# A change to a kernel

A Trainium2 kernel in Tile. Each change is traced through the code before it is run; then its result is given, and at the end why.

## The inputs

From the reference program:

~~~python
D_MODEL = 1024
BATCH = 1
SEQ = 1024
DEPTH = 1
DEC_BATCH = 1
DEC_SEQ = 64
PAST_LEN = 512
CHUNK = 64
Q_BLOCK = 128
NORM_EPS = 1e-6
SSM_D_INNER = 2 * D_MODEL
SSM_HEAD_DIM = 64
SSM_HEADS = SSM_D_INNER // SSM_HEAD_DIM
SSM_GROUPS = 4
SSM_HEADS_PER_GROUP = SSM_HEADS // SSM_GROUPS
SSM_D_STATE = 128
SSM_CONV = 4
SSM_CONV_DIM = SSM_D_INNER + 2 * SSM_GROUPS * SSM_D_STATE
DT_MIN = 1e-3
DT_MAX = 1e-1
ATT_HEADS = 8
ATT_HEAD_DIM = 64
ATT_QK_WIDTH = 2 * ATT_HEADS * ATT_HEAD_DIM
ATT_V_WIDTH = ATT_HEADS * 2 * ATT_HEAD_DIM
ROPE_THETA = 500000.0
ROT_DIM = ATT_HEAD_DIM // 4
D_FF = 2816
FFN_CONV = 3
IN_SIZES = (SSM_D_INNER, SSM_CONV_DIM, SSM_HEADS, ATT_QK_WIDTH, ATT_QK_WIDTH, ATT_V_WIDTH, D_MODEL, D_MODEL)
IN_WIDTH = sum(IN_SIZES)
kernel_name = "hybrid_ssd_diffattn_convffn_stream_step"
~~~

The reference program's inputs, by name, type and shape:

~~~text
x_prompt: float32 [1, 1024, 1024]
x_sample: float32 [1, 64, 1024]
cache_k: float32 [1, 1, 512, 16, 64]
cache_v: float32 [1, 1, 512, 8, 128]
state_ssm: float32 [1, 1, 32, 64, 128]
state_ssm_conv: float32 [1, 1, 3, 3072]
state_ffn_conv: float32 [1, 1, 2, 2816]
norm_mix_w: float32 [1, 1024]
w_in: float32 [1, 1024, 10272]
ssm_conv_w: float32 [1, 4, 3072]
ssm_conv_b: float32 [1, 3072]
ssm_dt_bias: float32 [1, 32]
ssm_a_log: float32 [1, 32]
ssm_d: float32 [1, 32]
ssm_norm_w: float32 [1, 2048]
q_norm_w: float32 [1, 64]
k_norm_w: float32 [1, 64]
lambda_q1: float32 [1, 64]
lambda_k1: float32 [1, 64]
lambda_q2: float32 [1, 64]
lambda_k2: float32 [1, 64]
subln_w: float32 [1, 128]
w_branch_ssm: float32 [1, 2048, 1024]
w_branch_attn: float32 [1, 1024, 1024]
w_out: float32 [1, 1024, 1024]
norm_ffn_w: float32 [1, 1024]
w_up: float32 [1, 1024, 5632]
ffn_conv_w: float32 [1, 3, 2816]
ffn_conv_b: float32 [1, 2816]
w_down: float32 [1, 2816, 1024]
~~~

## The kernel

This version passes the check below. Parts that the changes do not touch are left out, as marked.

~~~python
import math
from itertools import chain
from contextlib import ExitStack
import concourse.bass as bass
import concourse.tile as tile
from concourse import mybir
from concourse._compat import with_exitstack
F32 = mybir.dt.float32
R32 = mybir.dt.float32r
AF = mybir.ActivationFunctionType
ALU = mybir.AluOpType
AX = mybir.AxisListType
PSUM = bass.MemoryType.PSUM
DRAM = bass.MemoryType.DRAM
P = 128
D = 1024
KT = D // P
TP, TS = 1024, 64
T = TP + TS
PAST = 512
WIDE = ((0, 384), (384, 384), (768, 320))
HT = T // 2
# ... lines 23 to 33 left out
ORD = (0, 1, 5, 2, 3, 4, 6)
QW = T // 4
ROWS = dict(fa=4, fb=4, fu=4, fs=2, fp=3, fh=2)
PARTS = ("b11", "t2", "b21", "t3", "t1", "t4", "b22")
FPADW = 2 + TP + 2 + TS
# ... lines 39 to 51 left out
DEEP = 2
PROBS = 5
RAW = 6
IN_ROWS = dict(fs=2, fu=2, fp=4, fc=3, fx=2, ss=2)
ZS = 3
AHEAD_IN = 100
AHEAD = 100
ZR = 3
# ... lines 60 to 66 stand in the diff
         + [("z", i) for i in range(ZS)] + [x for i in range(ZS) for x in (*(("c", 4 * i + j) for j in range(4)), ("z", ZS + i))])
O_MIX, O_FFN, O_CW, O_CB, O_SN, O_D = 0, 8, 16, 112, 136, 152
O_QN, O_KN, O_FW, O_FB, O_CS = 168, 176, 184, 250, 272
O_FS, O_DTB, O_AL, O_SUB, O_LAM = 344, 388, 420, 452, 580
N_PRM = 836
@with_exitstack
def hybrid_layer(ctx: ExitStack, tc: tile.TileContext, xT, xt, prm, cst, rope, wvd, win, wbs, wba, wout, wup, wdn,
                 ckT, cv, st0, yT, kT, v, ssm, conv, ffn):
    nc = tc.nc
    V, S, G, PE = nc.vector, nc.scalar, nc.gpsimd, nc.tensor
    act = S.activation
    load = nc.sync.dma_start
    dram = ctx.enter_context(tc.tile_pool(name="dram", bufs=1, space=DRAM))
    cp = ctx.enter_context(tc.tile_pool(name="cp", bufs=1))
    def scratch(name, shape, dt=F32):
        return dram.tile(shape, dt, name=name, tag=name)
    q_st, k_st = (scratch(n, [2 * D, T]) for n in ("q_st", "k_st"))
    q_r, k_r = (scratch(n, [D, T]) for n in ("q_r", "k_r"))
    c_st = scratch("c_st", [2 * D, PAST])
    p_sc = {n: scratch(f"p_{n}", [4 * P, HT]) for n in ("t3", "t1", "t4", "b22", "b12")}
    m_sc, n_sc = scratch("m_sc", [D, T]), scratch("n_sc", [D, T])
    x_sc = scratch("x_sc", [3 * D, T])
    o_sc, y_sc = scratch("o_sc", [2 * D, T]), scratch("y_sc", [3 * D, T])
    z_sc, g_sc = scratch("z_sc", [2 * D, T]), scratch("g_sc", [2 * D, T])
    a_sc = scratch("a_sc", [9, 32, P])
    r_sc = scratch("r_sc", [9, P])
    h_sc = scratch("h_sc", [DFF, T])
    t_sc = scratch("t_sc", [DFF, T])
    par = cp.tile([P, N_PRM], F32, name="par")
    con = cp.tile([P, 4 * P], F32, name="con")
    ident, ones, tri, blk = (con[:, i * P : (i + 1) * P] for i in range(4))
    eps_t = cp.tile([P, 1], F32, name="eps_t")
    V.memset(eps_t, EPS)
    def col(o):
        return par[:, o : o + 1]
    pm = ctx.enter_context(tc.tile_pool(name="pm", bufs=2, space=PSUM))
    more, at_bank = (None, 0), 0
    def acc(w):
        nonlocal at_bank
        pool, n = more
        at_bank = (at_bank + 1) % (n + 2)
        pool, tag = (pool, "mx") if at_bank < n else (pm, "mm")
        t = pool.tile([P, 512], F32, name=tag, tag=tag)
        return t[:, :w]
    wp = tc.alloc_tile_pool(name="wp", bufs=1, side="right")
    extra, turn, ahead, quick = None, 0, AHEAD_IN, QUICK
    def weight_tiles(k, m, pool=None):
        nonlocal turn
# ... lines 115 to 117 left out
        w = p.tile([P, WMAX], F32, name="w_f", tag="w_f", bufs=b)
        hi = p.tile([P, WMAX], R32, name="w_hi", tag="w_hi", bufs=b)
# ... lines 120 to 128 left out
    def product(ps, terms):
        n = len(terms)
        for i, (a_hi, a_lo, b_hi, b_lo) in enumerate(terms):
            PE.matmul(ps, a_hi, b_hi, start=i == 0, stop=False)
            PE.matmul(ps, a_hi, b_lo, start=False, stop=False)
            PE.matmul(ps, a_lo, b_hi, start=False, stop=i == n - 1)
    def product_over(ps, w_hi, w_lo, rows_of):
        product(ps, [(w_hi[:, k], w_lo[:, k], *rows_of[k]) for k in range(KT)])
    def project(block, evac):
        w_hi, w_lo = weights(block, KT, P)
        for (c, w), rows_of in zip(CH, plain):
            ps = acc(w)
# ... lines 141 to 144 left out
    def units_of(name, s, at=None):
# ... lines 146 to 149 left out
    def branch(stage, side, src, wts, gates, adds, out, step=1):
        def next_to(m, c, w):
            tiles = []
            for d, r0 in ([(g_sc, gates)] if gates is not None else []) + [(d, 0) for d in adds]:
                t = side()[:, :w]
                load(out=t, in_=d[r0 + P * m : r0 + P * (m + 1), c : c + w])
                tiles.append(t)
# ... lines 157 to 161 left out
        for i, (c, w) in enumerate(CH):
            tiles = {(f"b{h + 1}{i // 2 + 1}", i % 2): units_of(f"b{h + 1}{i // 2 + 1}", i % 2) for h in range(2)}
            parts.append(k_rows(tiles, i // 2, i % 2))
            for k in range(0, KT, step):
                if stage is None:
                    for u, t in enumerate(tiles[f"b{k // 4 + 1}{i // 2 + 1}", i % 2]):
# ... lines 168 to 175 left out
        for ms in TURNS:
            wt = [weights(wts[m], KT, P) for m in ms]
            for (c, w), rows_of in zip(CH, parts):
                for m, (w_hi, w_lo) in zip(ms, wt):
                    beside = ready.pop((m, c)) if (m, c) in ready else next_to(m, c, w)
                    if gates == 0:
                        seen["tanh"] = act(beside[0], beside[0], AF.Tanh, scale=0.5)
                    to = beside[0] if beside else side()[:, :w]
                    ps = acc(w)
                    product_over(ps, w_hi, w_lo, rows_of)
                    with tc.high_priority(ahead):
                        if not beside:
# ... lines 188 to 190 left out
                        else:
                            V.tensor_tensor(out=beside[1], in0=beside[1], in1=ps, op=ALU.add)
                    if adds:
                        V.scalar_tensor_tensor(to, to, 1.0, beside[1], ALU.add, ALU.mult)
                        V.tensor_tensor(out=to, in0=to, in1=beside[2], op=ALU.add)
# ... lines 196 to 199 left out
    def run(gen):
        for _ in gen:
            pass
    def rstd_of(pool, out, mean, w, tag, scale=1.0, top=384, t=None):
        t = t or [pool.tile([P, top], F32, name=f"{tag}{i}", tag=f"{tag}{i}") for i in range(2)]
        u, r = (x[: out.shape[0], :w] for x in t)
        act(u, mean, AF.Ln, bias=eps_t[: out.shape[0]], scale=scale)
        act(r, u, AF.Exp, scale=-0.5)
        act(u, r, AF.Square, scale=math.sqrt(0.5 * scale))
        V.scalar_tensor_tensor(u, mean, EPS / scale, u, ALU.add, ALU.mult)
        V.scalar_tensor_tensor(out, u, -1.5, r, ALU.add, ALU.mult)
    dq = tc.alloc_tile_pool(name="dq", bufs=1)
    nacum, decs = (dq.tile([P, 9, 32], F32, name=n) for n in ("nacum", "decs"))
    dtt = dq.tile([P, 2, 9, 32], F32, name="dtt")
    dt_tok, dtw = dtt[:, 0], dtt[:, 1]
# ... lines 215 to 220 left out
    ps1 = None
    psv = tc.alloc_tile_pool(name="psv", bufs=6, space=PSUM)
    more = psv, 6
    def stat(w):
        t = ps1.tile([P, 512], F32, name="st", tag="st")
        return t[:, :w]
    nx = tc.alloc_tile_pool(name="nx", bufs=1, side="right")
    st = tc.alloc_tile_pool(name="st", bufs=1, side="right")
# ... lines 229 to 232 left out
    with tc.high_priority(QUICK):
        load(out=par[:, :O_CW], in_=prm[:, :O_CW])
        V.tensor_scalar_mul(par[:, :O_CW], par[:, :O_CW], -1.0)
    load(out=par[:, O_DTB:O_AL], in_=prm[:, O_DTB:O_AL])
    def plain_rows():
        c = 0
        for x, w in enumerate(NORM):
# ... lines 240 to 244 left out
            for k in range(KT):
                hi, lo = (t[:, k, c % 384 : c % 384 + w] for t in xn[c // 384])
                act(hi, xc[:, k, :w], AF.Copy, scale=col(O_MIX + k))
# ... lines 248 to 253 left out
    def token_roots():
        V.memset(rtok, 1.0)
        for a, b in ROOTS:
            for i in range(a, b):
                n = min(P, T - i * P)
# ... lines 259 to 263 left out
    def staged(name):
        return st.tile([P, 384], F32, name=name, tag="zr", bufs=ZR)
    def values(f, w2, dt=None):
        m = 256 if dt is None else 272
        for i in range(9):
            n = min(P, T - i * P)
            ps = acc(m)[:n]
# ... lines 271 to 273 left out
            with tc.high_priority(quick or ahead):
                act(vo[:n], ps[:, :256], AF.Copy, scale=rtok[:n, i : i + 1])
                if dt is not None:
                    V.scalar_tensor_tensor(dt[:n, i, 16 * f : 16 * f + 16], ps[:, 256:], rtok[:n, i : i + 1],
                                           par[:n, O_DTB + 16 * f : O_DTB + 16 * f + 16], ALU.mult, ALU.add)
            load(out=v[P * i : P * i + n, 256 * f : 256 * (f + 1)], in_=vo[:n])
            yield
    V.memset(dtw[TS:, 8], 0.0)
    more_rows, roots = plain_rows(), token_roots()
    w2 = [weight_tiles(4, 272) for u in range(2)]
    with tc.high_priority(QUICK):
        for u, by in enumerate((1, 2)):
            next(more_rows)
            for k in range(0, 4, by):
                load(out=w2[u][0][:, k : k + by], in_=wvd[u].rearrange("p (k m) -> p k m", k=4)[:, k : k + by])
        for u, by in enumerate((1, 2)):
            w, hi, lo = w2[u]
            for k in range(0, 4, by):
                for _ in range(by):
                    next(more_rows)
                S.copy(hi[:, k : k + by], w[:, k : k + by])
                V.tensor_tensor(out=lo[:, k : k + by], in0=w[:, k : k + by], in1=hi[:, k : k + by], op=ALU.subtract)
    next(roots)
    by_k = lambda sets: [[t[:, k] for t in s[-2:]] for s in sets for k in range(4)]
    two = [values(0, by_k(w2), dtw)]
    ahead = QUICK
    next(two[0])
    ahead = AHEAD_IN
    with tc.high_priority(SOON):
        next(more_rows)
    next(roots)
    for _ in range(LEAD):
        next(two[0])
    two.append(values(1, by_k([weights(wvd[2 + u], 4, 272, p) for u, p in enumerate((extra, first))]), dtw))
    next(two[1])
    run(more_rows)
    run(roots)
    for i in range(8):
        for u in two:
            next(u, None)
        if i == 3:
            load(out=con, in_=cst)
            for a, b in ((O_CW, O_DTB), (O_AL, N_PRM)):
                load(out=par[:, a:b], in_=prm[:, a:b])
            for a, b, by in ((O_SN, O_SN + 4 * ZS, -1.0), (O_SN + 4 * ZS, O_D, -0.5), (O_QN, O_FW, -1.0)):
                V.tensor_scalar_mul(par[:, a:b], par[:, a:b], by)
    for u in two:
        run(u)
    quick = None
    psv.release()
    ps1 = s1.enter_context(tc.tile_pool(name="ps1", bufs=1, space=PSUM))
    more = s1.enter_context(tc.tile_pool(name="psx", bufs=5, space=PSUM)), 5
    first.release()
    extra.release()
    st.release()
    nx.release()
    extra = None
    un1 = tc.alloc_tile_pool(name="xq", bufs=1, side="right")
    st = tc.alloc_tile_pool(name="st", bufs=1, side="right")
    raw = tc.alloc_tile_pool(name="raw", bufs=1, side="right")
    un2 = None
    ps = stat(P)
    PE.matmul(ps[:9], rtok, ident, start=True, stop=True)
    S.copy(rt, ps[:9])
    load(out=r_sc, in_=rt)
    load(out=rrow, in_=r_sc.rearrange("a b -> (a b)")[:T].unsqueeze(0).to_broadcast([P, T]))
    w2 = [weights(win[B_V + u], 4, 256) for u in range(2)]
    third = values(2, by_k(w2))
# ... lines 342 to 344 left out
        w = wp.tile([P, WMAX], F32, name="w_f", tag="w_f", bufs=2)[:, :1024]
# ... lines 346 to 351 left out
    fourth = values(3, w3)
# ... lines 353 to 355 left out
        V.tensor_tensor(out=lo, in0=src, in1=hi, op=ALU.subtract)
# ... lines 357 to 361 left out
    for s in range(2):
        parts["t2", s] = units_of("t2", s, "b12")
    def raw_row(name):
        return raw.tile([P, T], F32, name=name, tag="raw", bufs=RAW)
    def rooted(k):
        x = [raw_row("xr") for _ in range(2)]
# ... lines 368 to 371 left out
        t, u = raw_row("xt1"), raw_row("xt3")
        (b11, b12), (b21, b22), (t1, t2), (t3, t4) = ((y[:, :HT], y[:, HT:]) for y in (*x, t, u))
# ... lines 374 to 377 left out
        V.tensor_tensor(out=t1, in0=b12, in1=b11, op=ALU.subtract)
        put("b21", b21)
        yield
        V.tensor_tensor(out=t2, in0=b22, in1=t1, op=ALU.subtract)
        V.tensor_tensor(out=t3, in0=b22, in1=b12, op=ALU.subtract)
        V.tensor_tensor(out=t4, in0=b21, in1=t2, op=ALU.subtract)
        put("t2", t2)
# ... lines 385 to 436 stand in the diff
    ahead = AHEAD
    raw.release()
    st.release()
    rr.release()
# ... lines 441 to 443 left out
    rows_r = tc.alloc_tile_pool(name="rg", bufs=1, side="right")
    def row(tag, name, dt=F32):
        if tag == "fa":
            return rows_l.tile([P, KT * P], dt, name=name, tag=tag, bufs=4)
        w = {"fp": HT + 6, "fc": HT + 3, "ss": T, "fs": 4 * P}.get(tag, HT)
        return rows_r.tile([P, w], dt, name=name, tag=tag, bufs=IN_ROWS[tag])
    def couple(t, n=2):
        return t[:, : n * QW].rearrange("p (a t) -> p a t", a=n)
    def left_parts(blocks, early=None, by=G, order=(0, 1, 2, 3)):
        a = []
        for src in blocks:
            w = wp.tile([P, WMAX], F32, name="w_f", tag="w_f", bufs=2)
# ... lines 456 to 459 left out
        s1, s2 = (row("fs", x)[:, :n] for x in ("ws1", "ws2"))
        by.tensor_tensor(out=s1, in0=q21, in1=q22, op=ALU.add)
        by.tensor_tensor(out=s2, in0=s1, in1=q11, op=ALU.subtract)
        def own(src):
            t = row("fa", "wh", R32)
# ... lines 465 to 467 left out
        def shared():
            t = [wp.tile([P, WMAX], R32, name=x, tag=x, bufs=2) for x in ("w_hi", "w_lo")]
            for i, src in enumerate((s1, q22)):
# ... lines 471 to 486 left out
        by.tensor_tensor(out=s2, in0=q12, in1=s2, op=ALU.subtract)
        hi, lo = (wp.tile([P, WMAX], R32, name=x, tag=x, bufs=2)[:, :n] for x in ("w_hi", "w_lo"))
        split(hi, lo, s2)
        yield 6, (hi, lo)
    def more_left(f):
        x = next(coming, None)
# ... lines 493 to 496 left out
    seen = {}
# ... lines 498 to 505 left out
    def load_part(n, at=None):
# ... lines 507 to 510 left out
    def in_pair(n):
        kind, j = INPUT[n]
        u1, u2 = row("fx" if n == 1 else "fu", "u1"), row("fu", "u2")
        banks, out = {}, {}
        def pile(key, p, s, start):
            if start:
                banks[key, s] = acc(W2[s])
            ps, w, b = banks[key, s], left[n][p], parts[PARTS[p], s]
# ... lines 519 to 526 stand in the diff
                out[r, c] = row("fp", "pre")
            a, w = O2[s], W2[s]
            if kind != "c":
                return [(out[r, c][:, a : a + w], slice(0, w))]
            if c == 0 or s == 0:
                return [(out[r, c][:, 3 + a : 3 + a + w], slice(0, w))]
            m = TP - HT - a
            return [(out[r, c][:, 3 + a : 3 + a + m], slice(0, m)), (out[r, c][:, 6 + a + m : 6 + a + w], slice(m, w))]
        def conv(r, c):
            f, pre, m = 2 * j + r, out[r, c], TP - HT
# ... lines 537 to 539 left out
            else:
                G.tensor_copy(pre[:, 0:3], out[r, 0][:, HT : HT + 3])
                G.tensor_copy(pre[:, m + 3 : m + 6], par[:, O_CS + 3 * f : O_CS + 3 * f + 3])
# ... lines 543 to 545 left out
            cc = row("fc", "cc")
            act(cc[:, :n], pre[:, :n], AF.Identity, bias=col(O_CB + f), scale=cw(0))
# ... lines 548 to 552 left out
            else:
                load(out=x_sc[P * f : P * (f + 1), HT:TP], in_=cc[:, :m])
                load(out=x_sc[P * f : P * (f + 1), TP:], in_=cc[:, m + 3 : HT + 3])
        def done(r, c):
            cs = slice(HT * c, HT * (c + 1))
            if kind == "c":
                if (r, c) == (1, 1):
                    return
                conv(r, c)
                if (r, c) == (1, 0):
                    conv(1, 1)
                return
            t = out[r, c][:, :HT]
            f = 2 * j + r
            if kind == "z":
                act(t, t, AF.Silu)
            else:
                if kind not in squares:
                    squares[kind] = row("ss", "ss")
                ss = squares[kind][:, cs]
                if (kind, c) not in begun_squares:
                    begun_squares.add((kind, c))
                    act(ss, t, AF.Square)
                else:
                    sq = row("fc", "sq")[:, :HT]
                    act(sq, t, AF.Square)
                    V.tensor_tensor(out=ss, in0=ss, in1=sq, op=ALU.add)
            load(out={"z": z_sc, "q": q_r, "k": k_r}[kind][P * f : P * (f + 1), cs], in_=t)
        at = yield
        for _ in range(14):
# ... lines 583 to 586 left out
            elif p == 1:
                seen["read"] = V.tensor_tensor(out=u2[:, us], in0=pile("b", p, s, True), in1=u1[:, us], op=ALU.add)
            elif p == 3:
                seen["read"] = V.tensor_tensor(out=u1[:, us], in0=pile("b", p, s, False), in1=u1[:, us], op=ALU.add)
            else:
# ... lines 592 to 594 left out
                for dst, x in to(r, c, s):
                    if u is None:
                        S.copy(dst, ps[:, x])
                    else:
                        seen["read"] = V.tensor_tensor(out=dst, in0=ps[:, x], in1=u[:, us][:, x], op=ALU.add)
# ... lines 600 to 605 stand in the diff
            now, due = due, (finish, prepare())
            if now is not None:
                with tc.issue_after(seen["read"].ins):
                    now[0](*now[1])
            yield
        with tc.issue_after(seen["read"].ins):
            due[0](*due[1])
        yield
    def finishing(kind):
        d, to, keep, wcol = {"q": (q_r, q_st, None, lambda j: wq8[:, j : j + 1]),
                             "k": (k_r, k_st, kT, lambda j: col(O_KN + j))}[kind]
        yield
        yield
# ... lines 619 to 625 stand in the diff
        def put(x, hi, j, n, c, w):
            rows_at = lambda y, r0: y[r0 + P * j : r0 + P * (j + n), c : c + w].rearrange("(j p) t -> p j t", p=P)
            if keep is not None:
                load(out=rows_at(keep, 0), in_=x)
            lo = x.bitcast(R32)
            split(hi, lo, x)
            for u, y in enumerate((hi, lo)):
                load(out=rows_at(to, D * u), in_=y.bitcast(F32))
        def part_of(j, c):
            def prepare():
                x = row("fx", "x")
                load(out=x, in_=d[P * j : P * (j + 1), c : c + HT])
                return x,
            def finish(x):
                V.scalar_tensor_tensor(x, x, wcol(j), rs[:, c : c + HT], ALU.mult, ALU.mult)
                put(x.unsqueeze(1), row("fc", "xh", R32)[:, :HT].unsqueeze(1), j, 1, c, HT)
            return prepare, finish
        def turned(c):
            def prepare():
                x, cosine = couple(row("fx", "x")), couple(row("fc", "rp"))
# ... lines 646 to 648 left out
            def finish(x, cosine):
                for j in range(2):
                    V.scalar_tensor_tensor(x[:, j], x[:, j], wcol(j), rs[:, c : c + QW], ALU.mult, ALU.mult)
                co, si = (cosine[:, i].unsqueeze(1).to_broadcast([P, 2, QW]) for i in range(2))
                t = row("fc", "rt")
# ... lines 654 to 660 left out
        yield from in_turn([part_of(j, c) for j in range(2, KT) for c in (0, HT)])
        for c in range(0, T, QW):
            yield from in_turn([turned(c)])
    def cached_keys():
        def part_of(j):
            def prepare():
                x = row("fx", "x")[:, :PAST]
                load(out=x, in_=ckT[P * j : P * (j + 1), :])
                return x,
            def finish(x):
                hi = row("fc", "xh", R32)[:, :PAST]
                split(hi, x.bitcast(R32), x)
                for u, y in enumerate((hi, x)):
                    load(out=c_st[D * u + P * j : D * u + P * (j + 1), :], in_=y.bitcast(F32))
            return prepare, finish
        yield from in_turn([part_of(j) for j in range(KT)])
    def begun_in(n):
        u = in_pair(n)
        next(u)
        return u
    early = [plain_left(0), plain_left(1)]
    for n in ("t3", "t1", "t4", "b22"):
        load_part(n)
    left = {}
    coming = in_parts(0, early[0])
    for _ in range(7):
        more_left(0)
# ... lines 688 to 693 left out
        for at in both:
            pairs[i].send(at)
    for p, s in rest:
        pairs[0].send((p, s))
        if s == 1:
# ... lines 699 to 705 stand in the diff
        for at, (p, s) in enumerate(rest if n == 1 else [(p, s) for p in range(7) for s in range(2)]):
# ... lines 707 to 721 stand in the diff
    rows_l.release()
    un2.release()
    st = tc.alloc_tile_pool(name="st", bufs=1, side="right")
    s1.close()
    more = None, 0
    def gate_tiles(tiles):
        for j in tiles:
            def evac(ps, c, w):
# ... lines 730 to 732 left out
                else:
                    act(gt, ps, AF.Tanh, scale=0.5)
                seen["stored"] = load(out=g_sc[P * j : P * (j + 1), c : c + w], in_=gt)
            yield from project(win[B_G + j], evac)
    def z_tiles(tiles):
        for j in tiles:
            def evac(ps, c, w):
                zr = staged("zr")[:, :w]
                seen["tanh"] = act(zr, ps, AF.Tanh, scale=0.5)
                V.scalar_tensor_tensor(zr, zr, 1.0, ps, ALU.add, ALU.mult)
                seen["stored"] = load(out=z_sc[P * j : P * (j + 1), c : c + w], in_=zr)
            yield from project(win[B_Z + j], evac)
    def stream():
        for kind, which in ORDER:
            if kind == "g" and which[0] < KT:
                with tc.issue_after(seen["tanh"].ins):
# ... lines 749 to 751 left out
        for _ in CH:
            for u in two:
                yield next(u)
    filler, spare = stream(), 0.0
    def fill(rate):
        nonlocal spare
        spare += rate
        while spare > 0:
            w = next(filler, None)
            if w is None:
                break
            spare -= w / UNIT
    with (tc.tile_pool(name="ak", bufs=1) as ak, tc.tile_pool(name="at", bufs=1) as at,
          tc.tile_pool(name="psc", bufs=1, space=PSUM) as psc, tc.tile_pool(name="psa", bufs=1, space=PSUM) as pa):
        def head_tiles(h):
# ... lines 767 to 774 left out
            sides = ((0, 512), (512, T))
# ... lines 776 to 787 left out
            def values_of():
                load(out=v_t[:, :8], in_=v[0:TP, P * h : P * (h + 1)].rearrange("(a p) e -> p a e", p=P))
                load(out=v_t[:TS, 8], in_=v[TP:T, P * h : P * (h + 1)])
# ... lines 791 to 794 left out
            if h == 0:
# ... lines 796 to 799 left out
                later.append(cached)
# ... lines 801 to 808 left out
        def attend(h, i, tiles, o_t, ssq, s0):
            q_t, kh_t, kl_t, ch_t, cl_t, v_t, cv_t = tiles
            n = min(P, T - i * P)
            nk = P * (i + 1) if i < 8 else PAST + TS
            sm = at.tile([P, 2], F32, name="sm", tag="sm", bufs=4)
            mx = at.tile([P, 2], F32, name="mx", tag="mx", bufs=4)
            both = None
            sc = []
            for c in range(2):
# ... lines 818 to 823 left out
                sc.append(ps)
                for a in range(0, nk, 512):
# ... lines 826 to 830 left out
                    else:
                        r_hi, r_lo = kh_t[c][1][:, TP - 512 :], kl_t[c][1][:, TP - 512 :]
                    lhs = q_t[c][i // 4 > 0][:, P * i - 512 * (i > 3) : P * i - 512 * (i > 3) + n]
                    PE.matmul(ps[:n, a : a + b], lhs, r_hi, start=True, stop=False)
                    seen["scores"] = PE.matmul(ps[:n, a : a + b], lhs, r_lo, start=False, stop=True)
# ... lines 836 to 844 left out
            for c in range(2):
                p_t = at.tile([P, 1024], F32, name="p_t", tag="p_t", bufs=PROBS)
                dst = s0[:n, i : i + 1] if c == 0 else sm[:n, 0:1]
                act(p_t[:n, :nk], sc[c][:n, :nk], AF.Exp, bias=mx[:n, c : c + 1], accum_out=dst)
                pr.append(p_t)
            V.reciprocal(sm[:n, 1:2], sm[:n, 0:1])
# ... lines 851 to 855 left out
            for b0 in range(0, nb, 4):
                pt = pa.tile([P, 512], F32, name="pt", tag="pt", bufs=2)
                a4 = at.tile([P, 512], F32, name="a_t", tag="a_t", bufs=AT)
                a_t.append(a4)
                full = 0
                for b in range(b0, min(nb, b0 + 4)):
                    kw = min(P, nk - b * P)
                    PE.transpose(pt[:kw, (b - b0) * P : (b - b0) * P + n], pr[1][:n, b * P : b * P + kw], ident[:n, :n])
                    full += kw == P
                m3 = lambda x, k: x.rearrange("p (a b) -> p a b", b=P)[:, :k, :n]
                if full:
                    if (i + b0 // 4) % 2:
                        S.copy(m3(a4, full), m3(pt, full))
                    else:
# ... lines 870 to 875 stand in the diff
                if i < 8:
                    rhs = v_t[:, b]
                elif b < 4:
                    rhs = cv_t[:, b]
                else:
                    rhs = v_t[:TS, 8]
                PE.matmul(po[:n, :P], a_t[b // 4][:kw, b % 4 * P : b % 4 * P + n], rhs, start=b == 0, stop=b == nb - 1)
            S.copy(o_t[:n, i], po[:n, :P])
            act(po[:n, P : 2 * P], po[:n, :P], AF.Square, accum_out=ssq[:n, i : i + 1])
            yield
        def head_out(h, o_t, ssq, s0):
            ms, rs, t0, t1 = (at.tile([P, 9], F32, name=n, tag=n, bufs=2) for n in ("ms", "ors", "on0", "on1"))
            V.tensor_tensor(out=ms, in0=s0, in1=s0, op=ALU.mult)
            V.tensor_scalar(ms, ms, EPS * 128, None, ALU.mult)
            V.tensor_tensor(out=ms, in0=ms, in1=ssq, op=ALU.add)
            act(t0, ms, AF.Ln, scale=1.0 / 128)
            act(t0, t0, AF.Exp, scale=-0.5)
            V.tensor_scalar(ms, ms, -0.5 / 128, None, ALU.mult)
# ... lines 894 to 905 stand in the diff
                S.copy(hi, pt[:, :w])
# ... lines 907 to 912 stand in the diff
        with tc.issue_after(seen["stored"].ins):
            later.pop()()
        lam = at.tile([P, 4], F32, name="lam")
        lt = at.tile([P, 512], F32, name="lt", tag="a_t", bufs=AT)[:, :64]
        wsub = at.tile([P, P], F32, name="wsub")
        V.tensor_scalar_mul(wsub, par[:, O_SUB : O_SUB + P], 1.0 - LAMBDA_INIT)
        for i in range(2):
            a = O_LAM + 128 * i
            V.tensor_tensor(out=lt, in0=par[:, a : a + 64], in1=par[:, a + 64 : a + 128], op=ALU.mult)
            V.reduce_sum(lam[:, i : i + 1], lt, axis=AX.X)
            act(lam[:, i : i + 1], lam[:, i : i + 1], AF.Exp)
# ... lines 924 to 937 stand in the diff
                    tiles = head_tiles(h)
            elif h:
                tiles = head_tiles(h)
            o_t = at.tile([P, 9, P], F32, name="o_t", tag="o_t", bufs=2)
            ssq = at.tile([P, 9], F32, name="ssq", tag="ssq", bufs=2)
            s0 = at.tile([P, 9], F32, name="s0", tag="s0", bufs=2)
            V.memset(ssq, 1.0)
            V.memset(s0, 1.0)
# ... lines 946 to 965 stand in the diff
        def fetch(g, c, w):
            t = sin.tile([P, 6, 384], F32, name="in", tag="in", bufs=2)
            for u in range(2):
                load(out=t[:, u, :w], in_=x_sc[P * (16 + 4 * u + g) : P * (17 + 4 * u + g), c : c + w])
# ... lines 970 to 975 left out
        def ask(i, g, c, w, o):
            ch, h8 = (c + o) // P, slice(8 * g, 8 * g + 8)
            L = P if ch < 8 else TS
            bc = sin.tile([P, 8, P], F32, name="bc", tag="bc", bufs=4)
            load(out=bc[:, :, :L], in_=a_sc[ch, h8, :L].unsqueeze(0).to_broadcast([P, 8, L]))
            return bc
        def front(g, ch, o, bx, xs, bc):
            L = P if ch < 8 else TS
# ... lines 984 to 986 left out
            for u in range(2):
                half = slice(64 * u, 64 * u + 64)
                act(e2[half, :, :L], bc.rearrange("p (j u) t -> p u j t", u=2)[half, u, :, :L], AF.Exp)
            tr = psi.tile([P, 512], F32, name="tr", tag="tr")
            for j in range(4):
                PE.transpose(tr[:L, P * j : P * (j + 1)], xs[:, j, cs], ident)
            cb = psi.tile([P, 512], F32, name="cb", tag="cb")
            PE.transpose(cb[:L, 0:P], bx[:, 0, cs], ident)
            PE.matmul(cb[:L, P : P + L], bx[:, 0, cs], bx[:, 1, cs], start=True, stop=True)
# ... lines 996 to 999 left out
            tr3 = tr[:L].rearrange("p (e q) -> p e q", e=8).unsqueeze(1).to_broadcast([L, 2, 8, 64])
            V.tensor_tensor(out=xx[:L], in0=tr3, in1=dtt[:L, :, ch, h8].unsqueeze(3).to_broadcast([L, 2, 8, 64]), op=ALU.mult)
            G.affine_select(bc[:L, :, :L], bc[:L, :, :L], [[0, 8], [1, L]], ALU.is_ge, -1e30, base=0, channel_multiplier=-1)
            for e in range(8):
                act(bc[:L, e, :L], bc[:L, e, :L], AF.Exp, bias=nacum[:L, ch, 8 * g + e : 8 * g + e + 1])
            V.tensor_tensor(out=bc[:L, :, :L], in0=bc[:L, :, :L], in1=b_cb[:L, P : P + L].unsqueeze(1).to_broadcast([L, 8, L]), op=ALU.mult)
            return L, cs, bc, e2, b_cb, xdt, xw
        def back(g, ch, bx, y, state, start, L, cs, bc, e2, b_cb, xdt, xw):
            h8 = slice(8 * g, 8 * g + 8)
            yi = psi.tile([P, 4, P], F32, name="yi", tag="yi")
            for e in range(8):
                u = 64 * (e % 2)
                PE.matmul(yi[u : u + 64, e // 2, :L], xdt[:L, e], bc[:L, e, :L], start=True, stop=True)
            if ch == 8:
                state = start
            if state is not None:
                ye = pss.tile([P, 4, P], F32, name="ye", tag="ye")
                for j in range(4):
                    PE.matmul(ye[:, j, :L], state[:, P * j : P * (j + 1)], bx[:, 1, cs], start=True, stop=True)
# ... lines 1019 to 1023 left out
            PE.matmul(up, b_cb[:L, :P], xw[:L].rearrange("p e q -> p (e q)"), start=True, stop=True)
# ... lines 1025 to 1027 left out
            else:
                G.tensor_tensor(out=new.rearrange("p (e q) -> p e q", e=8), in0=state.rearrange("p (e q) -> p e q", e=8),
                                in1=decs[:, ch, h8].unsqueeze(2).to_broadcast([P, 8, 64]), op=ALU.mult)
                V.tensor_tensor(out=new, in0=new, in1=up, op=ALU.add)
            if ch >= 7:
                ends.append((ssm[ch - 7, :, 512 * g : 512 * (g + 1)], new))
# ... lines 1034 to 1041 left out
        def normed(g, c, w, xs, zt, y):
            ps = psi.tile([P, 512], F32, name="gst", tag="cb")[:, :w]
            PE.matmul(ps, ones, zt[:, 0], start=True, stop=True)
            rs = sp.tile([P, 384], F32, name="grs", tag="grs", bufs=2)[:, :w]
            with tc.high_priority(ahead):
                S.copy(rs, ps)
            rstd_of(sp, rs, rs, w, "gn", (1.0 if g < ZS else 0.25) / 512)
            return rs
        def scaled(g, c, w, xs, zt, y, rs):
            for j in range(4):
                V.scalar_tensor_tensor(y[:, j], y[:, j], col(O_SN + 4 * g + j), rs, ALU.mult, ALU.mult)
# ... lines 1053 to 1061 left out
            for u, t in enumerate((zt, y)):
# ... lines 1063 to 1065 left out
        def scan():
            spans = [(g, c, w) for g in range(4) for c, w in WIDE]
            steps = [(i, g, c, w, o) for i, (g, c, w) in enumerate(spans) for o in range(0, w, P)]
            got, due = [fetch(*x) for x in spans[:2]], None
            asked = [ask(*x) for x in steps[:3]]
            gates = [fetch_z(*x) for x in spans[:2]]
            def begin(n):
                if n == len(steps):
                    return None
                if n and n + 2 < len(steps):
                    asked.append(ask(*steps[n + 2]))
                i, g, c, w, o = steps[n]
                return front(g, (c + o) // P, o, *got[i], asked[n])
            coming = begin(0)
            for n, (i, g, c, w, o) in enumerate(steps):
                now, coming = coming, begin(n + 1)
                while ends:
                    d, t = ends.pop()
# ... lines 1084 to 1093 left out
                if o == 1 * P and due is not None:
                    rs = normed(*due)
                if o == 2 * P and due is not None:
                    scaled(*due, rs)
                    if i + 1 < len(spans):
                        gates.append(fetch_z(*spans[i + 1]))
                if c + o + P >= min(c + w, T):
# ... lines 1101 to 1104 left out
                    if i + 2 < len(spans):
                        got.append(fetch(*spans[i + 2]))
# ... lines 1107 to 1117 left out
        def branch_tiles():
            nonlocal bs
            bs = tc.alloc_tile_pool(name="bs", bufs=1, side="right")
            yield from branch(None, side, o_sc, wba, D, (), store(m_sc), 4)
            yield from branch(None, side, y_sc[: 2 * D], wbs[0], None, (), store(n_sc), 4)
        bs, late = None, chain(filler, branch_tiles())
        for i in scan():
            if i == BRANCH_AT and late is not None:
                filler, late = late, None
            fill(SCAN_STEPS)
        load(out=conv, in_=conv_o)
# ... lines 1129 to 1132 left out
    def unit(pool, tag):
# ... lines 1134 to 1156 left out
    def row(tag, name, dt=F32):
        w = {"fa": 4 * QW, "fb": 4 * QW + 8, "fp": 2 * QW + 4}.get(tag, 2 * QW)
        return rows.tile([P, w], dt, name=name, tag=tag, bufs=ROWS[tag])
# ... lines 1160 to 1164 left out
        w = wp.tile([P, WMAX], F32, name="w_f", tag="w_f", bufs=2)[:, :1024]
# ... lines 1166 to 1176 left out
        w_hi, w_lo = kept[m]
# ... lines 1178 to 1198 left out
    def norm(q):
        ps = psf.tile([P, 512], F32, name="st2", tag="st2")[:, :QW]
# ... lines 1201 to 1203 left out
        rs = t[1][:, :QW]
# ... lines 1205 to 1212 left out
    def differences(s):
        (b11, b21), (b12, b22) = x1[s], x1[2 + s]
        t2 = unit(*home[("t3", "b22")[s], 1][0]).bitcast(F32)
        V.tensor_tensor(out=b11, in0=b12, in1=b11, op=ALU.subtract)
        V.tensor_tensor(out=t2, in0=b22, in1=b11, op=ALU.subtract)
        part("t2", s, t2)
        yield
        V.tensor_tensor(out=b12, in0=b22, in1=b12, op=ALU.subtract)
# ... lines 1221 to 1224 left out
        V.tensor_tensor(out=b21, in0=b21, in1=t2, op=ALU.subtract)
# ... lines 1226 to 1248 left out
    third, fourth, firsts = norm(2), norm(3), differences(0)
# ... lines 1250 to 1266 left out
    def pair(f):
# ... lines 1268 to 1274 left out
        def pile(key, p, s, start):
# ... lines 1276 to 1278 left out
            for k in range(4):
                c = slice(P * k, P * (k + 1))
                for i, (x, y) in enumerate(((0, 0), (0, 1), (1, 0))):
                    PE.matmul(ps, w[x][:, c], b[y][:, k], start=start and k == i == 0, stop=k == 3 and i == 2,
                              skip_group_check=not start)
# ... lines 1284 to 1297 left out
        at = yield
# ... lines 1299 to 1335 left out
    for at in early + rest[0]:
# ... lines 1337 to 1339 left out
    for at in early:
        pairs[1].send(at)
    for at in rest[1]:
# ... lines 1343 to 1351 left out
        V.tensor_tensor(out=b11, in0=b12, in1=b11, op=ALU.subtract)
        V.tensor_tensor(out=b12, in0=b22, in1=b12, op=ALU.subtract)
        V.tensor_tensor(out=b22, in0=b22, in1=b11, op=ALU.subtract)
        V.tensor_tensor(out=b21, in0=b21, in1=b22, op=ALU.subtract)
# ... lines 1356 to 1358 left out
    parts, held, spare = {}, {}, []
# ... lines 1360 to 1366 left out
        load(out=raw, in_=d[r : r + P * n, QW * (2 * c + s) : QW * (2 * c + s + 1)].rearrange("(k p) t -> p k t", p=P))
        split(hi, lo, raw)
        parts[g, s, p] = hi, lo
        held[s, p] = at
# ... lines 1371 to 1389 left out
    def down_pair(i):
# ... lines 1391 to 1407 left out
        at = yield
        while at is not None:
# ... lines 1410 to 1416 left out
            for k in range(n):
                c = slice(P * k, P * (k + 1))
                for j, (y, z) in enumerate(((0, 0), (0, 1), (1, 0))):
                    PE.matmul(ps, w[y][:, c], b[z][:, k], start=start and k == j == 0, stop=k == n - 1 and j == 2,
                              skip_group_check=not start)
# ... lines 1422 to 1438 left out
                V.tensor_tensor(out=quadrant(5, "fp")[:, qs], in0=banks["d", s], in1=u1[:, qs], op=ALU.add)
# ... lines 1440 to 1447 left out
    for f in range(1, FT):
        coming = up_parts(f + 1) if f + 1 < FT else down_parts(0)
        u = pairs[1] if f == 1 else begun(f)
        steps = [(p, s) for p in range(7) for s in range(2)]
        if f == 1:
            steps = [(p, s) for p in (1, 3, 4, 5, 6) for s in range(2)]
        elif f + 1 == FT:
            steps = [(p, s) for s in range(2) for p in range(7)]
# ... lines 1456 to 1458 left out
        for at, (p, s) in enumerate(steps):
# ... lines 1460 to 1471 left out
    load(out=ffn, in_=ffn_o)
    spare.append(None)
    for i in range(4 * len(DOWN)):
# ... lines 1475 to 1478 left out
        steps = [(p, s) for p in range(7) for s in range(2)] if i % 4 in (1, 2) else [(p, s) for s in range(2) for p in ORD]
# ... lines 1480 to 1551 left out
def unpack(got):
# ... lines 1553 to 1558 left out
    st = ssm.reshape(2, P, 32, 64).transpose(0, 2, 3, 1)
# ... lines 1560 to 1564 left out
def kernel(**inputs):
# ... lines 1566 to 1572 left out
    for name, a in pack(inputs).items():
        arrays[f"in_{name}_dram"] = a
        args.append(nc.dram_tensor(f"in_{name}_dram", a.shape, _mybir.dt.from_np(a.dtype), kind="ExternalInput").ap())
    for i, (shape, dtype) in enumerate(_OUTS):
        dt = _mybir.dt.from_np(_np.dtype(dtype))
        args.append(nc.dram_tensor(f"out_{i}_dram", shape, dt, kind="ExternalOutput").ap())
# ... lines 1579 to 1582 left out
~~~

## The check

Each version is built for the chip and then run in the instruction-level simulator with its race detector on. The run must end, and the outputs must be finite and agree with the reference within bounds. A version can fail by a data race, a semaphore race, a deadlock, NaN or inf, wrong values, a read of memory that it has not written, or a refusal by the build. The simulator fills memory that was never written with NaN and refuses most reads of bytes that still belong to an earlier tile. Tile gives a tile its slot at its first write; tiles of one tag take their slots in the order in which the code first writes them, while other ready work may be reordered; a deadlock over slots is found when the kernel is built. The race detector takes semaphore waits and drains, with what follows from them, as order. Queue order serves between TensorE's matmuls and transposes, except in the row-tile case below; on another engine it does not order a compute instruction's write after an earlier compute instruction's read, whatever the distance. It also counts as data races, when nothing orders them, two engines on one PSUM bank and 32-partition quadrant, reads included; two matmuls from different row tiles of one tiling mode into one bank and quadrant; and two Pool instructions in which different Q7 cores both read or both write the same 16 partitions, the cores being counted from each operand's start partition. A wait on an engine's compute instruction covers its earlier compute instructions. Most reads of SBUF or PSUM bytes last written under another tensor's name are refused, padding included.

## Change 1, to the kernel above

~~~diff
--- before.py
+++ after.py
@@ -60,7 +60,7 @@
 LAST = 200
 FIRST = 4
 ATT_STEPS = 0.45
-SCAN_STEPS = 1.5
+SCAN_STEPS = 1.4
 BRANCH_AT = 4
 ORDER = (("g", (15, 14)), ("z", range(4 * ZS, 16)), ("g", range(13, 7, -1)), ("g", range(7, 1, -1)))
 INPUT = ([(k, i) for k in "qk" for i in range(4)]
@@ -385,52 +385,9 @@
         for n, y in (("t3", t3), ("t1", t1), ("t4", t4), ("b22", b22), ("b12", b12)):
             load(out=p_sc[n][P * k : P * (k + 1), :], in_=y)
         yield
-    def steps():
-        four = [raw_row(n) for n in ("da", "af")]
-        da, e, t = (four[0][:, 288 * i : 288 * (i + 1)].rearrange("p (a b) -> p a b", b=32) for i in range(3))
-        tail = raw_row("dt2")
-        t2 = tail[:, :288].rearrange("p (a b) -> p a b", b=32)
-        u = dtw
-        act(e, u, AF.Abs)
-        act(e, e, AF.Exp, scale=-1.0)
-        V.tensor_scalar_add(t, e, 2.0)
-        V.reciprocal(t, t)
-        V.tensor_tensor(out=t, in0=t, in1=e, op=ALU.mult)
-        V.tensor_tensor(out=t2, in0=t, in1=t, op=ALU.mult)
-        V.tensor_scalar(e, t2, 1.0 / 17, None, ALU.mult)
-        for n in (15, 13, 11, 9, 7, 5, 3):
-            V.scalar_tensor_tensor(e, e, 1.0 / n, t2, ALU.add, ALU.mult)
-        V.scalar_tensor_tensor(e, e, 1.0, t, ALU.add, ALU.mult)
-        V.tensor_scalar_max(u, u, 0.0)
-        V.scalar_tensor_tensor(dt_tok, e, 2.0, u, ALU.mult, ALU.add)
-        an = tail[:, 288:320]
-        act(an, par[:, O_AL : O_AL + 32], AF.Exp)
-        V.scalar_tensor_tensor(da, dt_tok, -1.0, an.unsqueeze(1).to_broadcast([P, 9, 32]), ALU.mult, ALU.mult)
-        V.memset(da[TS:, 8, :], 0.0)
-        flat = lambda x: x.rearrange("p a b -> p (a b)")
-        pa = acc(288)
-        PE.matmul(pa, tri, flat(da), start=True, stop=True)
-        V.tensor_scalar(flat(nacum), pa, -1.0, None, ALU.mult)
-        pl = acc(288)
-        PE.matmul(pl, ones, flat(da), start=True, stop=True)
-        act(flat(decs), pl, AF.Exp)
-        V.tensor_tensor(out=flat(dtw), in0=pl, in1=flat(nacum), op=ALU.add)
-        act(dtw, dtw, AF.Exp)
-        V.tensor_tensor(out=dtw, in0=dtw, in1=dt_tok, op=ALU.mult)
-        af = four[1][:32]
-        for c, w in WIDE:
-            pf = acc(512)
-            for i in range(c // P, -(-(c + w) // P)):
-                n = min(P, T - i * P)
-                PE.matmul(pf[:32, i * P - c : i * P - c + n], da[:n, i], tri[:n, :n], start=True, stop=True)
-            V.tensor_copy(af[:, c : c + w], pf[:32, :w])
-        load(out=a_sc[:8].rearrange("c h t -> h c t"), in_=af[:, :TP].rearrange("h (c t) -> h c t", t=P))
-        load(out=a_sc[8, :, :TS], in_=af[:, TP:T])
     making = chain(*(rooted(k) for k in range(4)))
-    for i, u in enumerate(chain(third, fourth)):
+    for u in chain(third, fourth):
         next(making, None)
-        if i == 9:
-            steps()
     run(making)
     wq8 = cp.tile([P, 8], F32, name="wq8")
     V.tensor_scalar_mul(wq8, par[:, O_QN : O_QN + 8], 0.125)
@@ -519,8 +476,8 @@
             for k in range(4):
                 c = slice(P * k, P * (k + 1))
                 for i, (x, y) in enumerate(((0, 0), (0, 1), (1, 0))):
-                    PE.matmul(ps, w[x][:, c], b[y][:, k], start=start and k == i == 0, stop=k == 3 and i == 2,
-                              skip_group_check=not start)
+                    seen["mm"] = PE.matmul(ps, w[x][:, c], b[y][:, k], start=start and k == i == 0, stop=k == 3 and i == 2,
+                                           skip_group_check=not start)
             return ps
         def to(r, c, s):
             if (r, c) not in out:
@@ -600,6 +557,57 @@
                 if s == 1:
                     done(r, c)
             at = yield
+    def steps():
+        four = row("ss", "st")
+        flat = [four[:, 288 * i : 288 * (i + 1)] for i in range(3)] + [row("fx", "dt2")[:, :288]]
+        da, e, t, t2 = (x.rearrange("p (a b) -> p a b", b=32) for x in flat)
+        u = dtw
+        act(e, u, AF.Abs)
+        act(e, e, AF.Exp, scale=-1.0)
+        V.tensor_scalar_add(t, e, 2.0)
+        V.reciprocal(t, t)
+        V.tensor_tensor(out=t, in0=t, in1=e, op=ALU.mult)
+        V.tensor_tensor(out=t2, in0=t, in1=t, op=ALU.mult)
+        yield
+        V.tensor_scalar(e, t2, 1.0 / 17, None, ALU.mult)
+        for n in (15, 13, 11, 9, 7, 5, 3):
+            V.scalar_tensor_tensor(e, e, 1.0 / n, t2, ALU.add, ALU.mult)
+        yield
+        V.scalar_tensor_tensor(e, e, 1.0, t, ALU.add, ALU.mult)
+        V.tensor_scalar_max(u, u, 0.0)
+        V.scalar_tensor_tensor(dt_tok, e, 2.0, u, ALU.mult, ALU.add)
+        an = four[:, 864:896]
+        act(an, par[:, O_AL : O_AL + 32], AF.Exp)
+        V.scalar_tensor_tensor(da, dt_tok, -1.0, an.unsqueeze(1).to_broadcast([P, 9, 32]), ALU.mult, ALU.mult)
+        V.memset(da[TS:, 8, :], 0.0)
+        yield
+        flat = lambda x: x.rearrange("p a b -> p (a b)")
+        pa = stat(288)
+        with tc.issue_after(seen["mm"].ins):
+            PE.matmul(pa, tri, flat(da), start=True, stop=True)
+        V.tensor_scalar(flat(nacum), pa, -1.0, None, ALU.mult)
+        yield
+        pl = stat(288)
+        with tc.issue_after(seen["mm"].ins):
+            PE.matmul(pl, ones, flat(da), start=True, stop=True)
+        act(flat(decs), pl, AF.Exp)
+        V.tensor_tensor(out=flat(dtw), in0=pl, in1=flat(nacum), op=ALU.add)
+        act(dtw, dtw, AF.Exp)
+        V.tensor_tensor(out=dtw, in0=dtw, in1=dt_tok, op=ALU.mult)
+        yield
+        for c, w in WIDE:
+            af = row("fc", "af")[:32, :w]
+            pf = stat(512)
+            with tc.issue_after(seen["mm"].ins):
+                for i in range(c // P, -(-(c + w) // P)):
+                    n = min(P, T - i * P)
+                    PE.matmul(pf[:32, i * P - c : i * P - c + n], da[:n, i], tri[:n, :n], start=True, stop=True)
+            V.tensor_copy(af, pf[:32, :w])
+            m = (min(c + w, TP) - c) // P
+            load(out=a_sc[c // P : c // P + m].rearrange("c h t -> h c t"), in_=af[:, : P * m].rearrange("h (c t) -> h c t", t=P))
+            if c + w > TP:
+                load(out=a_sc[8, :, :TS], in_=af[:, P * m : P * m + TS])
+            yield
     def in_turn(items):
         due = None
         for prepare, finish in items:
@@ -619,7 +627,8 @@
         rs = squares[kind]
         for c, w in WIDE:
             ps = stat(w)
-            PE.matmul(ps, blk, rs[:, c : c + w], start=True, stop=True)
+            with tc.issue_after(seen["mm"].ins):
+                PE.matmul(ps, blk, rs[:, c : c + w], start=True, stop=True)
             t = [row("fx", "n1") for _ in range(2)]
             rstd_of(None, rs[:, c : c + w], ps, w, "qn", 1.0 / 64, t=t)
             yield
@@ -699,7 +708,7 @@
             more_left(1)
     while len(left[1]) < 7:
         more_left(1)
-    beside = cached_keys()
+    beside = chain(steps(), cached_keys())
     for n in range(1, len(INPUT)):
         coming = in_parts(n + 1) if n + 1 < len(INPUT) else iter(())
         u = pairs[1] if n == 1 else begun_in(n)
@@ -707,15 +716,15 @@
             u.send((p, s))
             if s == 1:
                 more_left(n + 1)
-            if at % 2 == 0:
+            if at % 4 == 0:
                 next(beside, None)
             if n + 1 == len(INPUT) and (p, s) == (1, 1):
                 load_part("b12")
         while n + 1 < len(INPUT) and len(left[n + 1]) < 7:
             more_left(n + 1)
         del left[n]
-        if n in (3, 7):
-            beside = chain(beside, finishing("q" if n == 3 else "k"))
+        if n == 3:
+            beside = chain(finishing("q"), finishing("k"), beside)
     run(beside)
     plain = [k_rows(parts, c, s) for c in range(2) for s in range(2)]
     rows_r.release()
@@ -870,6 +879,7 @@
                         V.tensor_copy(m3(a4, full), m3(pt, full))
                 else:
                     V.tensor_copy(a4[:TS, :n], pt[:TS, :n])
+            yield
             po = pa.tile([P, 512], F32, name="po", tag="pt", bufs=2)
             for b in range(nb):
                 kw = min(P, nk - b * P)
@@ -894,12 +904,16 @@
             V.tensor_tensor(out=ms, in0=ms, in1=t0, op=ALU.mult)
             V.tensor_tensor(out=t1, in0=ms, in1=t0, op=ALU.mult)
             V.scalar_tensor_tensor(rs, t1, 1.5, t0, ALU.add, ALU.mult)
+            for i in range(9):
+                n = min(P, T - i * P)
+                V.scalar_tensor_tensor(o_t[:n, i], o_t[:n, i], rs[:n, i : i + 1], wsub[:n], ALU.mult, ALU.mult)
+            yield
+            yield
             for b0 in range(0, 9, 4):
                 pt = pa.tile([P, 512], F32, name="pt2", tag="pt", bufs=2)
                 top = min(9, b0 + 4)
                 for i in range(b0, top):
                     n = min(P, T - i * P)
-                    V.scalar_tensor_tensor(o_t[:n, i], o_t[:n, i], rs[:n, i : i + 1], wsub[:n], ALU.mult, ALU.mult)
                     PE.transpose(pt[:, (i - b0) * P : (i - b0) * P + n], o_t[:n, i], ident[:n, :n])
                 w = min(T, top * P) - b0 * P
                 hi, lo = (at.tile([P, 512], R32, name=n, tag="a_t", bufs=AT)[:, :w] for n in ("oh", "ol"))
@@ -907,6 +921,7 @@
                 V.tensor_tensor(out=lo, in0=pt[:, :w], in1=hi, op=ALU.subtract)
                 for u, t in enumerate((hi, lo)):
                     load(out=o_sc[D * u + P * h : D * u + P * (h + 1), b0 * P : b0 * P + w], in_=t.bitcast(F32))
+                yield
         fill(FIRST)
         later = []
         tiles = head_tiles(0)
@@ -924,14 +939,18 @@
         nlam = at.tile([P, 1], F32, name="nlam")
         V.tensor_tensor(out=nlam, in0=lam[:, 1:2], in1=lam[:, 0:1], op=ALU.subtract)
         V.tensor_scalar_add(nlam, nlam, -LAMBDA_INIT)
-        waiting = []
-        def settle(n):
+        waiting, ended = [], iter(())
+        def settle(n, rate=0.0):
+            nonlocal ended
             while len(waiting) > n:
                 unit, done = waiting.pop(0)
+                next(unit)
+                with tc.issue_after(seen["scores"].ins):
+                    fill(rate)
                 run(unit)
                 if done is not None:
-                    late.append(done)
-        late = []
+                    run(ended)
+                    ended = done()
         for h in range(8):
             if h == 1:
                 with tc.issue_after(seen["row"].ins):
@@ -946,20 +965,16 @@
             for x, i in enumerate(ATT_ORDER):
                 unit = attend(h, i, tiles, o_t, ssq, s0)
                 next(unit)
-                while late:
-                    late.pop(0)()
+                next(ended, None)
                 done = None
                 if i == ATT_ORDER[-1]:
                     done = lambda h=h, o=o_t, q=ssq, s=s0: head_out(h, o, q, s)
                 waiting.append((unit, done))
-                settle(DEEP)
-                with tc.issue_after(seen["scores"].ins):
-                    fill(ATT_STEPS)
+                settle(DEEP, ATT_STEPS)
                 if h == 0 and x < 3:
                     seen["row"] = seen["stored"]
         settle(0)
-        for f in late:
-            f()
+        run(ended)
     with (tc.tile_pool(name="sin", bufs=1) as sin, tc.tile_pool(name="sp", bufs=1) as sp,
           tc.tile_pool(name="psi", bufs=1, space=PSUM) as psi, tc.tile_pool(name="pss", bufs=1, space=PSUM) as pss):
         more = psi, 1
~~~

### Trace

1. Hunks in order.
 - SCAN_STEPS 1.5 to 1.4: filler rate in the scan.
 - `steps()` leaves the `raw` pool and the loop over third/fourth. Its `raw` tiles (tag raw, RAW=6) and `acc` banks go.
 - `pile`: stores the last matmul in `seen["mm"]`.
 - New generator `steps()`: tags ss, fx, fc, bank `st` of `ps1`, buffers nacum, decs, dtt, a_sc; 8 yields.
 - `finishing`: norm matmul put behind `seen["mm"]`.
 - `beside = chain(steps(), cached_keys())`; stepped at `at % 4 == 0`, was `at % 2`.
 - At n == 3: `chain(finishing("q"), finishing("k"), beside)`, replacing appends at n = 3 and 7.
 - `attend`: a yield between the probability transposes and `po`.
 - `head_out`: scaling moved ahead, now a generator with yields; tags a_t, pt.
 - `settle`, `waiting`, `ended`: new drive order, the fill between two halves of a unit.

2. Moved `steps()`, operands. `four` is ss, width T = 1088; da, e, t take 0..863, `an` 864..895, inside 1088. `dt2` is fx, width HT = 544, 288 used. `af` is fc, width HT + 3 = 547, w at most 384. First reader `act(e, u, AF.Abs)` reads dtw, filled by `values(0, ...)` and `values(1, ...)` plus the memset of `dtw[TS:, 8]`. e, t, t2, da are each written before they are read. For the last WIDE (768, 320): m = (1024 - 768)//128 = 2, load columns 0..255 to a_sc[6:8], then 256..319 to a_sc[8]. For (0, 384) and (384, 384), m = 3. a_sc[0..8] is all covered as before. The row factory `row` exists at that point, and `tri`, `ones` and O_AL were loaded at i == 3 of the earlier loop. Nothing amiss here.

3. PSUM. `stat` has one bank, tag st, bufs=1. pa, pl, three pf and the norm tiles use it in turn; each is read before the next is first written in the code. Partitions 0..31 of pf are written by matmuls with start=True on disjoint columns and read by one copy. `seen["mm"]` is set by every `pile`, and pairs[0] has run before the first `next(beside)`.

4. Tag ss, 2 slots, now three tiles: q squares (n = 0), `st` (n = 1), k squares (n = 4). Can k squares find a slot? It can if `st` is fully read in code before n = 4. The number of `next(beside)` calls: n = 2 runs 14 trips, at = 0, 4, 8, 12, giving 4; n = 3 gives 4; n = 1 gives ceil(len(rest)/4). `rest` is not printed in full, but `while len(left[1]) < 7` after its loop shows that pairs[1] still needs entries then, so it is not empty and has at most 14 entries: 1 to 4 calls. The total is 9 to 12. The eighth call finishes the third WIDE block, the last read of da. So `st` ends by n = 3 and its slot comes free for k squares.

5. What state is the generator in at the end of n = 3? Call 9 resumes `steps()`, which ends, and chain enters `cached_keys()`. `in_turn` evaluates `now, due = due, (finish, prepare())`. Call 9 therefore runs prepare(0): `x = row("fx", "x")[:, :PAST]` and `load(out=x, ...)`, the first write, so x0 has a slot. Call 10 prepares x1 and then finishes x0; call 11 prepares x2, finishes x1; call 12 prepares x3, finishes x2. `cached_keys` needs 9 calls in all, until call 17. With any total of 9 to 12, exactly one loaded fx tile is pending, its `finish` not yet traced.

6. At n == 3 the rebinding puts this half-run generator behind both finishings. Calls in finishing: 2 opening yields, 3 WIDE, 12 parts give 13, four `turned` give 8, so 26 each, 52 in all. From n = 4 on there are 4 calls per pair, so the pending x is finished only at call 53, in n = 17.

7. Does `finishing("q")` fit beside it? Its third call executes `t = [row("fx", "n1") for _ in range(2)]` and `rstd_of(..., t=t)`. There `act(u, mean, AF.Ln...)` writes the first, `act(r, u, AF.Exp...)` the second, `act(u, r, AF.Square...)` rewrites u, and the final `scalar_tensor_tensor(out, u, -1.5, r, ...)` reads both. Both are live at once. `IN_ROWS = dict(..., fx=2, ...)` gives two slots, and `row` passes `bufs=IN_ROWS[tag]`. The pending x holds one. u takes the other; r needs a third, and u cannot be released before r is written.

8. Could the scheduler run the pending `finish` earlier, since its data is ready? It first writes `hi = row("fc", "xh", R32)`. Tag fc is first written in code order, and ahead of it stand finishing's own fc tiles, such as `row("fc", "xh", R32)` in `part_of`. Its source is x multiplied by `rs[:, c : c + HT]`, and rs is the `out` of the norm that waits for r. So the chain is: r waits for the slot of cached x; cached x is freed by its split and loads; the split writes a fc tile queued behind finishing's fc tiles; those need rs, which needs r. The cycle closes.

9. Was this state absent before? Earlier, `chain(beside, finishing(...))` put finishing last, so `cached_keys` drained its pending x before the first n1. Only the new order strands a tile. At the start, `u1` of n = 1 is fx too and `dt2` the second. x0 comes at call 9, after the Horner yield freed `dt2`, and u1 is freed within n = 1's own sends, so that phase does not stall.

10. Is `finishing("k")` too early? It begins at call 27, within n = 10, after k squares end at n = 7. Order there is fine.

11. Attention changes. `attend` now yields after writing a_t and before `po`. `settle` does `next(unit)`, fill, `run(unit)`, so the a_t tiles of one unit are live only over the fill, which uses other pools. `head_out` moves the o_t scaling ahead of the transposes in the same order, and `run(ended)` drains the old one before `done()` replaces it. `AT` is not printed; nothing shown is exceeded.

12. Weighing. The fx cycle is independent of timing and of the unseen length of `rest`: a pending fx tile plus two simultaneous n1 tiles against two slots. It would be met while slots are allocated, before any simulation. The forecast is a deadlock over slots found at the build.

Verdict before the run: it deadlocks (chance of passing: 4 in 100).

### Result

The version deadlocked.

~~~text
DeadlockException: Deadlock detected!
Tile b1201_8551 (needed by I-8552, InstDMACopy from kernel.py::466) is waiting for a slot of tag 'b1201' (without tag= or offset=, a tile's tag is its name) of pool 'xq' (bufs=1); all of that tag's slots are held by t201_925.
Tile b1211_8556 (needed by I-8557, InstDMACopy from kernel.py::466) is waiting for a slot of tag 'b1211' (without tag= or offset=, a tile's tag is its name) of pool 'xq' (bufs=1); all of that tag's slots are held by t211_927.
Tile n1_2830 (needed by I-2832, InstActivation from kernel.py::207) is waiting for a slot of tag 'fx' of pool 'rg' (bufs=2); all of that tag's slots are held by n1_2829, x_2648.
Tile st_2905 (needed by I-2906, InstMatmult from kernel.py::631) is waiting for a slot of tag 'st' (without tag= or offset=, a tile's tag is its name) of pool 'ps1' (bufs=1); all of that tag's slots are held by st_2827.
Tile pre_3372 (needed by I-3373, InstTensorTensor from kernel.py::556) is waiting for a slot of tag 'fp' of pool 'rg' (bufs=4); all of that tag's slots are held by pre_3096, pre_3141, pre_3175, pre_3299.
Tile w_hi_3479 (needed by I-3481, InstTensorCopy from kernel.py::355) is waiting for a slot of tag 'w_hi' (without tag= or offset=, a tile's tag is its name) of pool 'wp' (bufs=2); all of that tag's slots are held by w_hi_3203, w_hi_3400.
Tile u1_3483 (needed by I-3498, InstTensorCopy from kernel.py::543) is waiting for a slot of tag 'fu' of pool 'rg' (bufs=2); all of that tag's slots are held by u1_3207, u2_3208.
Tile w_f_3797 (needed by I-3798, InstDMACopy from kernel.py::414) is waiting for a slot of tag 'w_f' (without tag= or offset=, a tile's tag is its name) of pool 'wp' (bufs=2); all of that tag's slots are held by w_f_3521, w_f_3523.
Tile mx_3546 (needed by I-3547, InstMatmult from kernel.py::479) is waiting for a slot of tag 'mx' (without tag= or offset=, a tile's tag is its name) of pool 'psx' (bufs=5); all of that tag's slots are held by mx_3359, mx_3382, mx_3485, mx_3507, mx_3532.
[cut]
~~~

## Trying a fix

Steps 5 to 7 found it: in the message, n1_2830 waits for tag fx of pool rg (bufs=2), held by n1_2829 and the stranded x_2648. Starting `cached_keys` only after both finishings keeps the change's order and strands no tile.

~~~diff
--- before.py
+++ after.py
@@ -709,5 +709,5 @@
     while len(left[1]) < 7:
         more_left(1)
-    beside = chain(steps(), cached_keys())
+    beside = steps()
     for n in range(1, len(INPUT)):
         coming = in_parts(n + 1) if n + 1 < len(INPUT) else iter(())
@@ -725,5 +725,5 @@
         del left[n]
         if n == 3:
-            beside = chain(finishing("q"), finishing("k"), beside)
+            beside = chain(beside, finishing("q"), finishing("k"), cached_keys())
     run(beside)
     plain = [k_rows(parts, c, s) for c in range(2) for s in range(2)]
~~~

The 9 to 12 calls up to n = 3 exhaust `steps()` in 8, so no loaded fx tile remains when the two n1 tiles are first written. Later, 52 finishing calls plus 9 cached calls run four to a pair, with `run(beside)` as backstop; the cached keys then share fc with `cc`. The reordered attention is still unrun and could hide a second fault, but its printed slot counts fit. Chance of passing: 77 in 100.

The patched version passed the check.

The run confirms that the fx wait is gone and that no second fault fails the check, though nothing was run on a chip. The patch cures the fault. "exhaust `steps()` in 8" is one short: the eighth call stops at the last yield, and the ninth ends the generator. The patch gives up the early start of `cached_keys()`: it begins at call 53 after n = 3, in n = 17, and up to four earlier calls do no work.

## Why change 1 failed

The deciding rule stands with the check: a tile gets its slot at its first write, and tiles of one tag are first written in code order. A loaded tile therefore keeps its slot when its last use needs a tile that is queued behind work which itself waits for that slot.

Before the change, `cached_keys()` had no `steps()` ahead of it and was stepped at `at % 2 == 0`. Its 9 calls fitted into the 14 of n = 2 and n = 3, so nothing was pending at the handover.

On a chip. The build stops while the instructions are being ordered, so no program exists and nothing reaches a chip.

The trace in hindsight. The forecast of the trace was right, and steps 5 to 8 decided it.

Step 12 is false in "independent of timing and of the unseen length of `rest`": with no entry in `rest` the total is 8 calls and no `x` is pending, so at least one entry is needed. Step 4 inferred that entry from `while len(left[1]) < 7`, which counts weights; it rested on left-out lines. The held `x` in the message settles it: at least 9 calls had run.

Step 9's "Only the new order strands a tile" is incomplete: the new order does so only together with the 8 yields of `steps()`, without which the 9 to 12 calls would have finished `cached_keys()`. Whether the old stepping would have finished it behind `steps()`, with 15 to 21 calls against the 17 needed, rests on the length of `rest`, which is not printed.

Step 11 left `AT` open. The patched version leaves the attention lines as the change wrote them and passes, so its slots suffice there.

To carry over. When a change reorders chained generators that prefetch tiles, find which tiles are loaded but unfinished at the switch, and count them with the tiles the next generator holds at once against the tag's `bufs`. Where the sum is larger, ask whether the work that frees a loaded tile waits for the next generator.
